# A change to a kernel

A Trainium2 kernel in Tile for eight cores. Each change is traced through the code before it is run; then its result is given, and at the end why.

## The inputs

From the reference program:

~~~python
D_MODEL = 2048
BATCH = 1
SEQ = 512
DEPTH = 1
CHUNK = 64
D_MIX = D_MODEL
D_LRU = D_MIX // 2
D_POOL = D_MIX - D_LRU
LRU_HEADS = 16
LRU_HEAD_DIM = D_LRU // LRU_HEADS
CONV_WIDTH = 4
LRU_C = 8.0
POOL_WINDOWS = (2, 4, 8, 16)
POOL_GROUPS = len(POOL_WINDOWS)
POOL_GROUP_DIM = D_POOL // POOL_GROUPS
D_FF = ((8 * D_MODEL + 3 * 256 - 1) // (3 * 256)) * 256
N_MOD = 6
EPS = 1e-6
kernel_name = "hybrid_rglru_pool_swiglu_adaln"
_drawn_inputs = setup_float32
def setup_float32(seed: int = 0) -> dict:
    key = jax.random.key(0)
    ks = jax.random.split(key, 24)
    f32 = jnp.float32
    nrm = lambda k, shape, s: jax.random.normal(k, shape, f32) * s
    a0 = jax.random.uniform(ks[12], (DEPTH, D_LRU), f32, 0.9, 0.999)
    s0 = a0 ** (1.0 / LRU_C)
    lam = jnp.log(s0) - jnp.log1p(-s0)
    return {
        "x": nrm(ks[0], (BATCH, SEQ, D_MODEL), 1.0),
        "c": nrm(ks[1], (BATCH, D_MODEL), 1.0),
        "w_ada": nrm(ks[2], (DEPTH, D_MODEL, N_MOD * D_MODEL), 0.5 * D_MODEL ** -0.5),
        "b_ada": nrm(ks[3], (DEPTH, N_MOD * D_MODEL), 0.02),
        "g_norm_mix": 1.0 + nrm(ks[4], (DEPTH, D_MODEL), 0.05),
        "w_in": nrm(ks[5], (DEPTH, D_MODEL, 2 * D_LRU + D_POOL), D_MODEL ** -0.5),
        "w_conv": nrm(ks[6], (DEPTH, CONV_WIDTH, D_LRU), CONV_WIDTH ** -0.5),
        "b_conv": nrm(ks[7], (DEPTH, D_LRU), 0.02),
        "w_rg_a": nrm(ks[8], (DEPTH, LRU_HEADS, LRU_HEAD_DIM, LRU_HEAD_DIM), LRU_HEAD_DIM ** -0.5),
        "b_rg_a": nrm(ks[9], (DEPTH, D_LRU), 0.02),
        "w_rg_i": nrm(ks[10], (DEPTH, LRU_HEADS, LRU_HEAD_DIM, LRU_HEAD_DIM), LRU_HEAD_DIM ** -0.5),
        "b_rg_i": nrm(ks[11], (DEPTH, D_LRU), 0.02),
        "lru_lambda": lam,
        "w_pool": nrm(ks[13], (DEPTH, POOL_GROUPS, POOL_GROUP_DIM, POOL_GROUP_DIM), POOL_GROUP_DIM ** -0.5),
        "ls_pool": 1.0 + nrm(ks[14], (DEPTH, POOL_GROUPS, POOL_GROUP_DIM), 0.1),
        "w_out": nrm(ks[15], (DEPTH, D_MIX, D_MODEL), D_MIX ** -0.5),
        "g_norm_ffn": 1.0 + nrm(ks[16], (DEPTH, D_MODEL), 0.05),
        "w_ffn_gate": nrm(ks[17], (DEPTH, D_MODEL, D_FF), D_MODEL ** -0.5),
        "w_ffn_up": nrm(ks[18], (DEPTH, D_MODEL, D_FF), D_MODEL ** -0.5),
        "w_ffn_down": nrm(ks[19], (DEPTH, D_FF, D_MODEL), D_FF ** -0.5),
        "g_norm_final": 1.0 + nrm(ks[20], (D_MODEL,), 0.05),
    }
def setup_float32(seed=0):
    import zlib
    import numpy as np
    out = dict(_drawn_inputs(seed))
    spreads = {}
    factors = {'g_norm_mix': 3.609,
     'b_conv': 4.122,
     'b_rg_a': 25.373,
     'b_rg_i': 8.0,
     'ls_pool': 2.951,
     'g_norm_ffn': 3.991}
    for name, (base, spread) in spreads.items():
        noise = np.random.default_rng([zlib.crc32(name.encode()), seed]).standard_normal(out[name].shape)
        drawn = base * np.exp(spread * noise) if base else spread * noise
        out[name] = __import__('jax').numpy.asarray(drawn.astype(out[name].dtype))
    for name, factor in factors.items():
        out[name] = (out[name] * factor).astype(out[name].dtype)
    return out
def setup_inputs():
    return {k: jnp.asarray(v).astype(jnp.bfloat16) for k, v in setup_float32(0).items()}
~~~

## The kernel

This version passes the check below.

~~~python
import ml_dtypes
import numpy as np
import concourse.bass as bass
from concourse import mybir
CORES = ("core_a", "core_b", "hbm")
F = mybir.ActivationFunctionType
A = mybir.AluOpType
BF = mybir.dt.bfloat16
F32 = mybir.dt.float32
EPS = 1e-6
def input_shard_spec():
    last = (None, CORES)
    return {
        "g_norm_mix": last,
        "g_norm_ffn": last,
        "w_conv": (None, None, CORES),
        "b_conv": last,
        "b_rg_a": last,
        "b_rg_i": last,
        "lru_lambda": last,
        "w_rg_a": (None, CORES, None, None),
        "w_rg_i": (None, CORES, None, None),
        "w_out": (None, None, CORES),
        "w_ffn_gate": (None, None, CORES),
        "w_ffn_up": (None, None, CORES),
        "w_ffn_down": (None, None, CORES),
        "g_norm_final": (CORES,),
    }
def pool_bands():
    out = np.zeros((8, 128, 272), np.float32)
    s = np.arange(128)[:, None]
    t = np.arange(128)[None, :]
    for r in range(8):
        w = 2 ** (r // 2 + 1)
        inside = (s <= t) & (s > t - w)
        out[r, :, 0:128] = inside / np.minimum(t + 1, w) - (s == t)
        out[r, :, 128:256] = inside / w - (s == t)
        t2 = np.arange(16)[None, :] + 128
        out[r, :, 256:272] = (s > t2 - w) / w
    return out.astype(ml_dtypes.bfloat16)
def kernel(tc, ins, outs):
    nc = tc.nc
    out = outs[0][0]
    T = 256
    K = 1024
    band_dram = nc.inline_tensor(pool_bands(), name="pool_bands")
    ident_dram = nc.inline_tensor(np.eye(128).astype(ml_dtypes.bfloat16), name="ident128")
    dve, act, pe, pool, sp = nc.vector, nc.scalar, nc.tensor, nc.gpsimd, nc.sync
    E = mybir.EngineType
    X = mybir.AxisListType.X
    with tc.sbuf_pool(name="keep", bufs=1) as keep, \
         tc.sbuf_pool(name="r1", bufs=1) as r1, \
         tc.sbuf_pool(name="r2", bufs=1) as r2p, \
         tc.sbuf_pool(name="r3", bufs=1) as r3, \
         tc.sbuf_pool(name="r4", bufs=1) as r4, \
         tc.psum_pool(name="ps", bufs=8) as psp, \
         tc.manual_schedule(engines={E.PE, E.Activation, E.DVE, E.Pool, E.SP}):
        def ps_tile(dtype=F32):
            return psp.tile([128, 512 if dtype == F32 else 1024], dtype, tag="ps", name="ps")
        def kt(shape, dtype, name, bufs=None):
            return keep.tile(shape, dtype, name=name, tag=name, bufs=bufs)
        place = {"xrb": 40 * K, "hst": 40 * K + 2112}
        at = 40 * K + 2112 + 2048
        for n, b in (("xc", 1024), ("gr", 1024), ("gl", 1024), ("tr", 1024), ("ti", 1024), ("a", 1024), ("tn", 1024), ("xcb", 512), ("x1", 1024), ("sq2", 512), ("x1b2", 512)):
            place[n] = at
            at += 2 * b
        place["xn"] = place["tr"]
        def et(shape, dtype, name, bufs=None):
            if name in place:
                return r2p.tile(shape, dtype, name=name, tag=name, bufs=bufs, offset=place[name])
            return kt(shape, dtype, name, bufs)
        st1g = kt([128, 8, 4], F32, "st1g")
        s2g = kt([128, 8, 2], F32, "s2g")
        hg = [r1.tile([128, 8, 2, T], BF, name=f"hg{c}", offset=8 * K * c) for c in range(2)]
        yg = [r2p.tile([128, 8, 2, T], BF, name=f"yg{c}", offset=8 * K * c) for c in range(2)]
        sg = [kt([128, 8, 2], F32, f"sg{c}") for c in range(2)]
        zg = [kt([128, 8, 2, T], BF, f"zg{c}") for c in range(2)]
        def meet(shared, n):
            return tc.collective(replica_groups=[list(range(8))], shared_outs=[t[:] for t in shared], sems=n)
        AG3 = "R p f -> S p R f"
        AG4 = "R p j f -> S p R j f"
        first = meet([st1g, s2g, *hg, *yg, *sg, *zg], 10)
        cc = first.__enter__()
        sems = list(cc.sems)
        def gather(dst, src, pat):
            s = sems.pop(0)
            cc.remote_dma_broadcast_einops(dst[:], src[:], remote_sem=s, repeat=pat)
            cc.wait_inc(s, 16, acquire=[dst[:]])
        DEPTH = 3
        queued = []
        sync_dep = mybir.DependencyInfo(mybir.DependencyClass.Sync, mybir.DependencyReason.DATA)
        def load(o, i):
            d = sp.dma_start(out=o, in_=i)
            if len(queued) >= DEPTH:
                tc.add_manual_dep(d.ins, queued[-DEPTH].ins.name, sync_dep, reason="queue depth")
            queued.append(d)
        wo = r4.tile([128, 16, 256], BF, name="wo", offset=0)
        wov = ins["w_out"][0].rearrange("(k p) m -> p k m", p=128)
        def load_wo(k):
            load(wo[:, k:k + 4, :], wov[:, k:k + 4, :])
        crow = kt([16, 128], BF, "crow")
        prow = kt([20, 128], BF, "prow")
        ident = kt([128, 128], BF, "ident")
        wpl = r3.tile([128, 8, 256], BF, name="wpl", offset=0)
        wplv = ins["w_pool"][0].rearrange("g (h c) d -> c (g h) d", c=128)
        act.dma_start(out=crow[:], in_=ins["c"][0].rearrange("(j p) -> j p", p=128))
        act.dma_start(out=ident[:], in_=ident_dram[:, :])
        act.dma_start(out=wpl[:, 0:4], in_=wplv[:, 0:4])
        pool.dma_start(out=prow[0:4, :], in_=ins["w_conv"][0])
        for i, n in enumerate(("b_conv", "b_rg_a", "b_rg_i", "lru_lambda")):
            (pool if i % 2 else act).dma_start(out=prow[4 + i:5 + i, :], in_=ins[n][:, :])
        act.dma_start(out=prow[8:10, :], in_=ins["g_norm_mix"][0].rearrange("(j p) -> j p", p=128))
        act.dma_start(out=prow[10:12, :], in_=ins["g_norm_ffn"][0].rearrange("(j p) -> j p", p=128))
        pool.dma_start(out=prow[12:20, :], in_=ins["ls_pool"][0].rearrange("g (j p) -> (g j) p", p=128))
        pid = sp.partition_id()
        xs = kt([128, 4, 256], BF, "xs")
        load(xs[:], ins["x"][0].rearrange("(t p) (r m) -> p t r m", p=128, r=8)[:, :, bass.ds(pid, 1), :].rearrange("p t r m -> p t (r m)"))
        badar = kt([6, 256], BF, "badar")
        bview = ins["b_ada"][0].rearrange("(t r m) -> t r m", t=6, r=8)
        sp.dma_start(out=badar[:], in_=bview[:, bass.ds(pid, 1), :].rearrange("t r m -> t (r m)"))
        aview = ins["w_ada"][0].rearrange("(k p) (t r m) -> p k t r m", p=128, t=6, r=8)
        def load_ada(t):
            if t == 5:
                w = kt([128, 16, 256], BF, "ada5")
            else:
                w = r2p.tile([128, 16, 256], BF, name="ada", tag="ada", bufs=3, offset=16 * K)
            for k in range(0, 16, 4):
                load(w[:, k:k + 4, :], aview[:, k:k + 4, t, bass.ds(pid, 1), :].rearrange("p k r m -> p k (r m)"))
            return w
        ada = {1: load_ada(1), 0: load_ada(0)}
        win = [r1.tile([128, 16, 128], BF, name=f"win{c}", offset=16 * K + 4 * K * c) for c in range(3)]
        wiv = ins["w_in"][0].rearrange("(k p) (c r m) -> p k c r m", p=128, c=3, r=8)
        def load_win(c):
            for k in range(0, 16, 4):
                load(win[c][:, k:k + 4, :], wiv[:, k:k + 4, c, bass.ds(pid, 1), :].rearrange("p k r m -> p k (r m)"))
        load_win(0)
        wra = kt([128, 128], BF, "wra")
        wri = kt([128, 128], BF, "wri")
        pool.memset(wra[:], 0.0)
        pool.memset(wri[:], 0.0)
        for h in range(2):
            q = slice(64 * h, 64 * h + 64)
            sp.dma_start(out=wra[q, q], in_=ins["w_rg_a"][0, h])
            sp.dma_start(out=wri[q, q], in_=ins["w_rg_i"][0, h])
        load_win(1)
        band = kt([128, 272], BF, "band")
        sp.dma_start(out=band[:], in_=band_dram[bass.ds(pid, 1), :, :].rearrange("r p t -> p (r t)"))
        load_win(2)
        load_wo(8)
        load_wo(12)
        load(wpl[:, 4:8], wplv[:, 4:8])
        ada[2] = load_ada(2)
        load_wo(0)
        load_wo(4)
        ada[4] = load_ada(4)
        ada[3] = load_ada(3)
        bgt2 = kt([1, 256], BF, "bgt2")
        sp.dma_start(out=bgt2[:], in_=bview[5:6, bass.ds(pid, 1), :].rearrange("t r m -> t (r m)"))
        gfr = kt([1, 256], BF, "gfr")
        sp.dma_start(out=gfr[:], in_=ins["g_norm_final"][:].rearrange("(o m) -> o m", o=1))
        guv = [ins[n][0].rearrange("(k p) f -> p k f", p=128) for n in ("w_ffn_gate", "w_ffn_up")]
        gu = []
        for k in range(0, 16, 2):
            g = r1.tile([128, 2, 1408], BF, name=f"gu{k}", offset=2816 * (14 - k))
            load(g[:, :, 0:704], guv[0][:, k:k + 2, :])
            load(g[:, :, 704:1408], guv[1][:, k:k + 2, :])
            gu += [g[:, 0, :], g[:, 1, :]]
        ada[5] = load_ada(5)
        dn = kt([128, 8, 5, 256], BF, "dn")
        dnh = kt([64, 8, 256], BF, "dnh")
        dv = ins["w_ffn_down"][0].rearrange("(r f) d -> r f d", r=8)
        load(dnh[:], dv[:, 640:704].rearrange("r p d -> p r d"))
        for r in range(8):
            load(dn[:, r], dv[r, 0:640].rearrange("(j p) d -> p j d", p=128))
        ones = kt([128, 128], BF, "ones")
        epst = kt([128, 1], F32, "epst")
        xrb = et([128, 515], F32, "xrb")
        dve.memset(epst[:], EPS)
        dve.memset(ones[:], 1.0)
        dve.memset(xrb[:, 0:3], 0.0)
        warm = kt([128, 1], F32, "warm")
        act.activation(warm[:], epst[:], F.Tanh)
        pt = ps_tile(BF)
        pe.transpose(pt[:, 0:16], crow[:, :], ident[0:16, 0:16])
        pcc = kt([128, 16], F32, "pcc")
        dve.tensor_copy(pcc[:], pt[:, 0:16])
        cth = kt([128, 16], F32, "c_th")
        cact = kt([128, 16], BF, "cact")
        act.activation(cth[:], pcc[:], F.Tanh, scale=0.5)
        dve.scalar_tensor_tensor(cth[:], cth[:], 1.0, pcc[:], op0=A.add, op1=A.mult)
        dve.tensor_scalar(cact[:], cth[:], 0.5, None, op0=A.mult)
        pt = ps_tile(BF)
        for j in range(2):
            pe.transpose(pt[:, 6 * j:6 * j + 6], badar[:, 128 * j:128 * j + 128], ident[0:6, 0:6])
        bada = kt([128, 2, 6], F32, "bada")
        dve.tensor_copy(bada[:].rearrange("p j t -> p (j t)"), pt[:, 0:12])
        pt = ps_tile(BF)
        pe.transpose(pt[:, 0:20], prow[:, :], ident[0:20, 0:20])
        pc = kt([128, 20], F32, "pc")
        dve.tensor_copy(pc[:], pt[:, 0:20])
        wcv = [pc[:, i:i + 1] for i in range(4)]
        bconv, lam = pc[:, 4:5], pc[:, 7:8]
        sm = kt([128, 16], F32, "sm")
        ab, e, w1, d, eq, ls, s4, n4, ha, hi = [sm[:, i:i + 1] for i in range(10)]
        dve.scalar_tensor_tensor(ab, lam, -1.0, lam, op0=A.mult, op1=A.min)
        ssq = kt([128, 4], F32, "ssq")
        junk = kt([128, 256], BF, "junk", bufs=2)
        act.activation(e, ab, F.Exp)
        act.activation(w1, e, F.Ln, bias=1.0)
        for t in range(4):
            dve.scalar_tensor_tensor(junk[:], xs[:, t, :], 1.0, xs[:, t, :], op0=A.mult, op1=A.mult, accum_out=ssq[:, t:t + 1])
        gather(st1g, ssq, AG3)
        xsT = kt([128, 2, 512], BF, "xsT")
        for j in range(2):
            p = ps_tile(BF)
            for t in range(4):
                pe.transpose(p[:, 128 * t:128 * t + 128], xs[:, t, 128 * j:128 * j + 128], ident[:])
            act.activation(xsT[:, j, :], p[:, 0:512], F.Copy)
        def rstd_rows(stat, n):
            r = kt([128, 4], F32, "rrow", bufs=3)
            dve.tensor_reduce(r[:, 0:n], stat[:].rearrange("p r t -> p t r"), axis=X, op=A.add)
            act.activation(r[:, 0:n], r[:, 0:n], F.Sqrt, scale=1.0 / 2048, bias=epst[:])
            dve.reciprocal(r[:, 0:n], r[:, 0:n])
            p = ps_tile()
            for i in range(n):
                g = kt([128, 128], BF, "diag", bufs=4)
                dve.tensor_scalar(g[:], ident[:], r[:, i:i + 1], None, op0=A.mult)
                pe.matmul(p[:, 128 * i:128 * i + 128], ones[:], g[:], start=True, stop=True)
            return p
        mod = kt([128, 2, 6], F32, "mod")
        gs1 = kt([128, 2], F32, "gs1")
        xn = et([128, 2, 512], F32, "xn")
        hb = [kt([128, 2, T], BF, f"hb{c}") for c in range(2)]
        def ada_cols(t):
            p = ps_tile()
            for k4 in range(0, 16, 4):
                for j in range(2):
                    for k in range(k4, k4 + 4):
                        pe.matmul(p[:, j:j + 1], ada[t][:, k, 128 * j:128 * j + 128], cact[:, k:k + 1], start=k == 0 and j == 0, stop=k == 15 and j == 1)
            dve.tensor_tensor(mod[:, :, t], p[:, 0:2], bada[:, :, t], op=A.add)
        def warm_pe(n):
            p = ps_tile()
            for i in range(n):
                pe.matmul(p[:, 0:256], ones[:], xsT[:, 0, 0:256], start=True, stop=True)
        def norm_in(c):
            for j in range(2):
                dve.tensor_tensor(xn[:, j, T * c:T * c + T], xsT[:, j, T * c:T * c + T], rows[:, T * c:T * c + T], op=A.mult)
        def modulate_in(c):
            for j in range(2):
                dve.tensor_scalar(hb[c][:, j, :], xn[:, j, T * c:T * c + T], gs1[:, j:j + 1], mod[:, j, 0:1], op0=A.mult, op1=A.add)
            gather(hg[c], hb[c], AG4)
        ada_cols(1)
        dve.scalar_tensor_tensor(gs1[:], mod[:, :, 1], 1.0, pc[:, 8:10], op0=A.add, op1=A.mult)
        dve.tensor_scalar(d, e, 1.0, -1.0, op0=A.add, op1=A.add)
        dve.tensor_scalar(eq, d, 0.0, None, op0=A.is_equal)
        dve.tensor_tensor(d, d, eq, op=A.add)
        dve.reciprocal(d, d)
        dve.tensor_tensor(w1, w1, d, op=A.mult)
        dve.tensor_tensor(w1, w1, eq, op=A.add)
        dve.tensor_tensor(w1, w1, e, op=A.mult)
        dve.tensor_scalar(ls, lam, 0.0, None, op0=A.min)
        dve.tensor_tensor(ls, ls, w1, op=A.subtract)
        dve.tensor_scalar(s4, ls, 4.0, None, op0=A.mult)
        dve.tensor_scalar(n4, ls, -4.0, None, op0=A.mult)
        dve.tensor_scalar(ha, pc[:, 5:6], 0.5, None, op0=A.mult)
        dve.tensor_scalar(hi, pc[:, 6:7], 0.5, None, op0=A.mult)
        rows = rstd_rows(st1g, 4)
        act.activation(warm[:], epst[:], F.Tanh)
        norm_in(0)
        ada_cols(0)
        modulate_in(0)
        norm_in(1)
        warm_pe(16)
        hst = et([128, 512], F32, "hst")
        xpt = kt([128, 4, 128], BF, "xpt")
        yt = [kt([128, 2, T], BF, f"yt{c}") for c in range(2)]
        def ft(n, dt=F32):
            return et([128, T], dt, n, bufs=2)
        def hk(c, k):
            return hg[c][:, k // 2, k % 2, :]
        def mix(c):
            lo = 3 + T * c
            pr, pg = ps_tile(), ps_tile()
            for k in range(16):
                pe.matmul(pr[:, 0:T], win[0][:, k, :], hk(c, k), start=k == 0, stop=k == 15)
            act.activation(xrb[:, lo:lo + T], pr[:, 0:T], F.Copy)
            xc, xcb = ft("xc"), ft("xcb", BF)
            act.activation(xc[:], pr[:, 0:T], F.Identity, scale=wcv[3], bias=bconv)
            for i in (2, 1, 0):
                dve.scalar_tensor_tensor(xc[:], xrb[:, lo - 3 + i:lo - 3 + i + T], wcv[i], xc[:], op0=A.mult, op1=A.add)
            dve.tensor_copy(xcb[:], xc[:])
            if c == 0:
                modulate_in(1)
            for k in range(16):
                pe.matmul(pg[:, 0:T], win[1][:, k, :], hk(c, k), start=k == 0, stop=k == 15)
            q = ps_tile()
            pe.matmul(q[:, 0:T], wra[:], xcb[:], start=True, stop=True)
            pe.matmul(q[:, T:2 * T], wri[:], xcb[:], start=True, stop=True)
            tr, ti, a, tn, gr, gl = [ft(n) for n in ("tr", "ti", "a", "tn", "gr", "gl")]
            act.activation(gr[:], pg[:, 0:T], F.Copy)
            act.activation(gl[:], gr[:], F.Square)
            pool.tensor_scalar(gl[:], gl[:], 0.044715 * 0.7978845608028654, 0.7978845608028654, op0=A.mult, op1=A.add)
            pool.tensor_tensor(gl[:], gl[:], gr[:], op=A.mult)
            act.activation(tr[:], q[:, 0:T], F.Tanh, scale=0.5, bias=ha)
            act.activation(a[:], tr[:], F.Exp, scale=s4, bias=s4)
            act.activation(tn[:], tr[:], F.Tanh, scale=n4, bias=n4)
            act.activation(ti[:], q[:, T:2 * T], F.Tanh, scale=0.5, bias=hi)
            act.activation(gl[:], gl[:], F.Tanh)
            dve.tensor_tensor(tr[:], a[:], a[:], op=A.mult)
            dve.scalar_tensor_tensor(tn[:], tr[:], 1.0, tn[:], op0=A.add, op1=A.mult)
            dve.scalar_tensor_tensor(ti[:], ti[:], 1.0, xc[:], op0=A.add, op1=A.mult)
            act.activation(tn[:], tn[:], F.Sqrt, scale=0.25)
            if c:
                fold_pool()
            for t in (2 * c, 2 * c + 1):
                p = ps_tile()
                for k in range(16):
                    pe.matmul(p[:, 0:128], hk(c, k)[:, 128 * (t % 2):128 * (t % 2) + 128], win[2][:, k, :], start=k == 0, stop=k == 15)
                act.activation(xpt[:, t, :], p[:, 0:128], F.Copy)
            dve.scalar_tensor_tensor(gl[:], gl[:], 1.0, gr[:], op0=A.add, op1=A.mult)
            dve.tensor_tensor(ti[:], ti[:], tn[:], op=A.mult)
            init = 0.0 if c == 0 else hst[:, T - 1:T]
            dve.tensor_tensor_scan(hst[:, T * c:T * c + T], a[:], ti[:], init, A.mult, A.add)
            dve.scalar_tensor_tensor(yt[c][:, 0, :], hst[:, T * c:T * c + T], 0.5, gl[:], op0=A.mult, op1=A.mult)
            p = ps_tile()
            for t in (2 * c, 2 * c + 1):
                b0 = 0 if t == 0 else 128
                o = 128 * (t % 2)
                pe.matmul(p[:, o:o + 128], xpt[:, t, :], band[:, b0:b0 + 128], start=True, stop=t == 0)
                if t:
                    pe.matmul(p[:, o:o + 16], xpt[:, t - 1, :], band[:, 256:272], start=False, stop=True)
            dve.tensor_copy(yt[c][:, 1, :], p[:, 0:T])
            gather(yg[c], yt[c], AG4)
            if c == 0:
                act.activation(warm[:], epst[:], F.Tanh)
        wpT = r3.tile([128, 4, 2, 256], BF, name="wpT", offset=4 * K)
        w2 = kt([128, 8, 256], BF, "w2")
        def fold_pool():
            for g in range(4):
                p = ps_tile(BF)
                for dt in range(2):
                    for h in range(2):
                        pe.transpose(p[:, 256 * dt + 128 * h:256 * dt + 128 * h + 128], wpl[:, 2 * g + h, 128 * dt:128 * dt + 128], ident[:])
                for dt in range(2):
                    dve.tensor_scalar(wpT[:, g, dt, :], p[:, 256 * dt:256 * dt + 256], pc[:, 12 + 2 * g + dt:13 + 2 * g + dt], None, op0=A.mult)
            for g in range(4):
                p = ps_tile()
                for h in range(2):
                    for dt in range(2):
                        pe.matmul(p[:, 256 * h:256 * h + 256], wpT[:, g, dt, 128 * h:128 * h + 128], wo[:, 8 + 2 * g + dt, :], start=dt == 0, stop=dt == 1)
                act.activation(w2[:, 2 * g:2 * g + 2, :].rearrange("p h m -> p (h m)"), p[:, 0:512], F.Copy)
        mix(0)
        mix(1)
        x1k = kt([128, 4, 256], BF, "x1k")
        gs2 = kt([128, 2], F32, "gs2")
        sh2 = kt([128, 2], F32, "sh2")
        def out_matmuls(c):
            p = ps_tile()
            for half, w in ((1, w2), (0, wo)):
                for j in range(2):
                    for r in range(8):
                        pe.matmul(p[:, T * j:T * j + T], w[:, r, 128 * j:128 * j + 128], yg[c][:, r, half, :], start=half == 1 and j == 0 and r == 0, stop=half == 0 and j == 1 and r == 7)
            return p
        def out_stats(c, p):
            x1 = []
            st = kt([128, 2], F32, f"st{c}")
            s = et([128, 2, T], BF, "sq2", bufs=1)
            for j in range(2):
                x = et([128, T], F32, "x1", bufs=2)
                dve.scalar_tensor_tensor(x[:], p[:, T * j:T * j + T], mod[:, j, 2:3], xsT[:, j, T * c:T * c + T], op0=A.mult, op1=A.add)
                act.activation(s[:, j, :], x[:], F.Square)
                x1.append(x)
            p = ps_tile()
            for i in range(2):
                for j in range(2):
                    pe.matmul(p[:, i:i + 1], s[:, j, 128 * i:128 * i + 128], ones[:, 0:1], start=j == 0, stop=j == 1)
            dve.tensor_copy(st[:], p[:, 0:2])
            gather(sg[c], st, AG3)
            return x1
        def out_gather(c, x1):
            z = kt([128, 2, T], BF, f"z{c}")
            for j in range(2):
                dve.tensor_scalar(z[:, j, :], x1[j][:], gs2[:, j:j + 1], None, op0=A.mult)
            gather(zg[c], z, AG4)
        def out_tokens(c, x1):
            b = et([128, 2, T], BF, "x1b2", bufs=1)
            for j in range(2):
                act.activation(b[:, j, :], x1[j][:], F.Copy)
            p = ps_tile(BF)
            for i in range(2):
                for j in range(2):
                    pe.transpose(p[:, 256 * i + 128 * j:256 * i + 128 * j + 128], b[:, j, 128 * i:128 * i + 128], ident[:])
            act.activation(x1k[:, 2 * c:2 * c + 2, :].rearrange("p t m -> p (t m)"), p[:, 0:512], F.Copy)
        cb = r3.tile([128, 16, 128], BF, name="cb", offset=0)
        for k in range(16):
            pool.tensor_scalar(cb[:, k, :], ones[:], cact[:, k:k + 1], None, op0=A.mult)
        ada_cols(2)
        po = out_matmuls(0)
        ada_cols(4)
        dve.scalar_tensor_tensor(gs2[:], mod[:, :, 4], 1.0, pc[:, 10:12], op0=A.add, op1=A.mult)
        x1 = out_stats(0, po)
        out_gather(0, x1)
        out_tokens(0, x1)
        ada_cols(3)
        dve.tensor_copy(sh2[:], mod[:, :, 3])
        gather(s2g, sh2, AG3)
        po = out_matmuls(1)
        x1 = out_stats(1, po)
        out_gather(1, x1)
        out_tokens(1, x1)
        warm_pe(16)
        def norm_rows(c):
            p = rstd_rows(sg[c], 2)
            rb = kt([128, T], BF, f"rb{c}")
            act.activation(rb[:], p[:, 0:T], F.Copy)
            return rb
        def norm_tile(c, k, rb):
            h = zg[c][:, k // 2, k % 2, :]
            dve.tensor_tensor(h, h, rb[:], op=A.mult)
            dve.tensor_scalar(h, h, s2g[:, k // 2, k % 2:k % 2 + 1], None, op0=A.add)
        def gu_w(k, m):
            return gu[k][:, 128 * m:128 * m + 128]
        def zk(c, k):
            return zg[c][:, k // 2, k % 2, :]
        rb = norm_rows(0)
        acc = [ps_tile() for _ in range(6)]
        def acc_half(m):
            return acc[m][:, 0:T] if m < 6 else acc[m - 6][:, T:2 * T]
        for k in range(16):
            norm_tile(0, k, rb)
            for m in (5, 0, 6, 1, 7, 2, 8, 3, 9, 4, 10):
                pe.matmul(acc_half(m), gu_w(k, m), zk(0, k), start=k == 0 and m < 6, stop=k == 15 and m >= 5)
        first.__exit__(None, None, None)
        rb1 = norm_rows(1)
        for k in range(16):
            norm_tile(1, k, rb1)
        act.activation(warm[:], epst[:], F.Silu)
        gt2 = kt([128, 256], F32, "gt2")
        gfb = kt([128, 256], F32, "gfb")
        def gt2_rows():
            p = ps_tile()
            for k in range(16):
                pe.matmul(p[:, 0:256], cb[:, k, :], ada[5][:, k, :], start=k == 0, stop=False)
            pe.matmul(p[:, 0:256], ones[0:1, :], bgt2[:], start=False, stop=True)
            pe.matmul(p[:, 256:512], ones[0:1, :], gfr[:], start=True, stop=True)
            dve.tensor_copy(gt2[:], p[:, 0:256])
            dve.tensor_copy(gfb[:], p[:, 256:512])
        fh, fg = [], []
        for c, o in ((0, 16 * K), (1, 0)):
            fh.append(r2p.tile([64, 8, T], BF, name=f"fh{c}", offset=o))
            fg.append([r2p.tile([128, 8, T], BF, name=f"fg{c}_{j}", offset=(o + 4 * K * (j + 1)) if c == 0 or j < 3 else 4 * K * (10 + j - 3)) for j in range(5)])
        og = [r2p.tile([128, 8, 256], BF, name=f"og{t}", offset=48 * K + 4 * K * t) for t in range(4)]
        osg = [kt([128, 8, 1], F32, f"osg{t}") for t in range(4)]
        second = meet([*fg[0], *fg[1], *fh, *og, *osg], 20)
        cc = second.__enter__()
        sems = list(cc.sems)
        def gate_silu(pgate, n=128):
            g = keep.tile([n, T], BF, name="fsil", tag=f"fsil{n}", bufs=3 if n == 128 else 1)
            act.activation(g[:], pgate, F.Silu)
            return g
        def multiply(c, j, g, lo, hi):
            n = 64 if j == 5 else 128
            f = keep.tile([n, T], BF, name="fo", tag="fo", bufs=3)
            dve.tensor_tensor(f[0:64, :], g[0:64, :], lo[64:128, :], op=A.mult)
            if j < 5:
                dve.tensor_tensor(f[64:128, :], g[64:128, :], hi[0:64, :], op=A.mult)
            gather(fh[c] if j == 5 else fg[c][j], f, AG3)
        g5 = gate_silu(acc[5][0:64, 0:T], 64)
        for j in range(5):
            g = gate_silu(acc[j][:, 0:T])
            multiply(0, j, g, acc[5][:, 0:T] if j == 0 else acc[j - 1][:, T:2 * T], acc[j][:, T:2 * T])
        multiply(0, 5, g5, acc[4][:, T:2 * T], None)
        prev = None
        for j in (5, 0, 1, 2, 3, 4):
            p = ps_tile()
            for h, m in ((0, 5),) if j == 5 else ((0, j), (1, 6 + j)):
                for k in range(16):
                    pe.matmul(p[:, T * h:T * h + T], gu_w(k, m), zk(1, k), start=k == 0, stop=k == 15)
            if j == 5:
                g5 = gate_silu(p[0:64, 0:T], 64)
                prev = p[:, 0:T]
            else:
                g = gate_silu(p[:, 0:T])
                multiply(1, j, g, prev, p[:, T:2 * T])
                prev = p[:, T:2 * T]
            if j == 2:
                gt2_rows()
        multiply(1, 5, g5, prev, None)
        act.activation(warm[:], epst[:], F.Sqrt)
        def down(t):
            c, i = t // 2, t % 2
            ts = slice(128 * i, 128 * i + 128)
            p = ps_tile()
            n = 0
            for j in (0, 1, 2, 3, 4, 5):
                for r in range(8):
                    lhs = fh[c][:, r, ts] if j == 5 else fg[c][j][:, r, ts]
                    rhs = dnh[:, r, :] if j == 5 else dn[:, r, j, :]
                    pe.matmul(p[:, 0:256], lhs, rhs, start=n == 0, stop=n == 47)
                    n += 1
            x2 = kt([128, 256], F32, "x2", bufs=2)
            dve.tensor_tensor(x2[:], p[:, 0:256], gt2[:], op=A.mult)
            dve.tensor_tensor(x2[:], x2[:], x1k[:, t, :], op=A.add)
            s = kt([128, 1], F32, f"fs{t}")
            act.activation(junk[:], x2[:], F.Square, accum_out=s[:])
            o = kt([128, 256], BF, "ot", bufs=2)
            dve.tensor_tensor(o[:], x2[:], gfb[:], op=A.mult)
            gather(osg[t], s, AG3)
            gather(og[t], o, AG3)
        def final(t):
            r = kt([128, 1], F32, f"fr{t}")
            dve.tensor_reduce(r[:], osg[t][:].rearrange("p r o -> p (o r)"), axis=X, op=A.add)
            act.activation(r[:], r[:], F.Sqrt, scale=1.0 / 2048, bias=epst[:])
            dve.reciprocal(r[:], r[:])
            o = r4.tile([128, 2048], BF, name="ofin", tag="ofin", bufs=2, offset=0)
            src = og[t][:].rearrange("p r m -> p (r m)")
            dve.tensor_scalar(o[:, 0:1280], src[:, 0:1280], r[:], None, op0=A.mult)
            act.activation(o[:, 1280:2048], src[:, 1280:2048], F.Copy, scale=r[:])
            sp.dma_start(out=out[128 * t:128 * t + 128, :], in_=o[:])
        for t in range(4):
            down(t)
            if t:
                final(t - 1)
        final(3)
        second.__exit__(None, None, None)
~~~

## The check

Each version is built for the chip and then run in the instruction-level simulator with its race detector on. The run must end, and the outputs must be finite and agree with the reference within bounds. A version can fail by a data race, a semaphore race, a deadlock, NaN or inf, wrong values, a read of memory that it has not written, or a refusal by the build. The simulator fills memory that was never written with NaN and refuses most reads of bytes that still belong to an earlier tile. Tile gives a tile its slot at its first write; tiles of one tag take their slots in the order in which the code first writes them, while other ready work may be reordered; a deadlock over slots is found when the kernel is built.

## Change 1, to the kernel above

~~~diff
--- before.py
+++ after.py
@@ -61,10 +61,10 @@
             return keep.tile(shape, dtype, name=name, tag=name, bufs=bufs)
         place = {"xrb": 40 * K, "hst": 40 * K + 2112}
         at = 40 * K + 2112 + 2048
-        for n, b in (("xc", 1024), ("gr", 1024), ("gl", 1024), ("tr", 1024), ("ti", 1024), ("a", 1024), ("tn", 1024), ("xcb", 512), ("x1", 1024), ("sq2", 512), ("x1b2", 512)):
+        for n, b in (("xc", 1024), ("gr", 1024), ("gl", 1024), ("tr", 1024), ("ti", 1024), ("a", 1024), ("tn", 1024), ("xcb", 512), ("sq2", 512), ("x1b2", 512)):
             place[n] = at
             at += 2 * b
-        place["xn"] = place["tr"]
+        place["x1"] = place["xc"]
         def et(shape, dtype, name, bufs=None):
             if name in place:
                 return r2p.tile(shape, dtype, name=name, tag=name, bufs=bufs, offset=place[name])
@@ -86,14 +86,18 @@
             s = sems.pop(0)
             cc.remote_dma_broadcast_einops(dst[:], src[:], remote_sem=s, repeat=pat)
             cc.wait_inc(s, 16, acquire=[dst[:]])
-        DEPTH = 3
+        QUEUE = 2.6
         queued = []
         sync_dep = mybir.DependencyInfo(mybir.DependencyClass.Sync, mybir.DependencyReason.DATA)
-        def load(o, i):
+        def load(o, i, us=0.76):
             d = sp.dma_start(out=o, in_=i)
-            if len(queued) >= DEPTH:
-                tc.add_manual_dep(d.ins, queued[-DEPTH].ins.name, sync_dep, reason="queue depth")
-            queued.append(d)
+            ahead = 0.0
+            for q, t in reversed(queued):
+                if ahead >= QUEUE:
+                    tc.add_manual_dep(d.ins, q.ins.name, sync_dep, reason="queue depth")
+                    break
+                ahead += t
+            queued.append((d, us))
         wo = r4.tile([128, 16, 256], BF, name="wo", offset=0)
         wov = ins["w_out"][0].rearrange("(k p) m -> p k m", p=128)
         def load_wo(k):
@@ -105,13 +109,24 @@
         wplv = ins["w_pool"][0].rearrange("g (h c) d -> c (g h) d", c=128)
         act.dma_start(out=crow[:], in_=ins["c"][0].rearrange("(j p) -> j p", p=128))
         act.dma_start(out=ident[:], in_=ident_dram[:, :])
-        act.dma_start(out=wpl[:, 0:4], in_=wplv[:, 0:4])
+        epst = kt([128, 1], F32, "epst")
+        warm = kt([128, 1], F32, "warm")
+        dve.memset(epst[:], EPS)
+        act.activation(warm[:], epst[:], F.Tanh)
         pool.dma_start(out=prow[0:4, :], in_=ins["w_conv"][0])
         for i, n in enumerate(("b_conv", "b_rg_a", "b_rg_i", "lru_lambda")):
             (pool if i % 2 else act).dma_start(out=prow[4 + i:5 + i, :], in_=ins[n][:, :])
         act.dma_start(out=prow[8:10, :], in_=ins["g_norm_mix"][0].rearrange("(j p) -> j p", p=128))
         act.dma_start(out=prow[10:12, :], in_=ins["g_norm_ffn"][0].rearrange("(j p) -> j p", p=128))
         pool.dma_start(out=prow[12:20, :], in_=ins["ls_pool"][0].rearrange("g (j p) -> (g j) p", p=128))
+        wra = kt([128, 128], BF, "wra")
+        wri = kt([128, 128], BF, "wri")
+        pool.memset(wra[:], 0.0)
+        pool.memset(wri[:], 0.0)
+        for h in range(2):
+            q = slice(64 * h, 64 * h + 64)
+            pool.dma_start(out=wra[q, q], in_=ins["w_rg_a"][0, h])
+            pool.dma_start(out=wri[q, q], in_=ins["w_rg_i"][0, h])
         pid = sp.partition_id()
         xs = kt([128, 4, 256], BF, "xs")
         load(xs[:], ins["x"][0].rearrange("(t p) (r m) -> p t r m", p=128, r=8)[:, :, bass.ds(pid, 1), :].rearrange("p t r m -> p t (r m)"))
@@ -134,52 +149,40 @@
             for k in range(0, 16, 4):
                 load(win[c][:, k:k + 4, :], wiv[:, k:k + 4, c, bass.ds(pid, 1), :].rearrange("p k r m -> p k (r m)"))
         load_win(0)
-        wra = kt([128, 128], BF, "wra")
-        wri = kt([128, 128], BF, "wri")
-        pool.memset(wra[:], 0.0)
-        pool.memset(wri[:], 0.0)
-        for h in range(2):
-            q = slice(64 * h, 64 * h + 64)
-            sp.dma_start(out=wra[q, q], in_=ins["w_rg_a"][0, h])
-            sp.dma_start(out=wri[q, q], in_=ins["w_rg_i"][0, h])
+        load(wpl[:, 0:4], wplv[:, 0:4])
+        load(wpl[:, 4:8], wplv[:, 4:8])
         load_win(1)
         band = kt([128, 272], BF, "band")
         sp.dma_start(out=band[:], in_=band_dram[bass.ds(pid, 1), :, :].rearrange("r p t -> p (r t)"))
         load_win(2)
         load_wo(8)
         load_wo(12)
-        load(wpl[:, 4:8], wplv[:, 4:8])
         ada[2] = load_ada(2)
         load_wo(0)
         load_wo(4)
         ada[4] = load_ada(4)
         ada[3] = load_ada(3)
-        bgt2 = kt([1, 256], BF, "bgt2")
-        sp.dma_start(out=bgt2[:], in_=bview[5:6, bass.ds(pid, 1), :].rearrange("t r m -> t (r m)"))
         gfr = kt([1, 256], BF, "gfr")
         sp.dma_start(out=gfr[:], in_=ins["g_norm_final"][:].rearrange("(o m) -> o m", o=1))
         guv = [ins[n][0].rearrange("(k p) f -> p k f", p=128) for n in ("w_ffn_gate", "w_ffn_up")]
         gu = []
         for k in range(0, 16, 2):
             g = r1.tile([128, 2, 1408], BF, name=f"gu{k}", offset=2816 * (14 - k))
-            load(g[:, :, 0:704], guv[0][:, k:k + 2, :])
-            load(g[:, :, 704:1408], guv[1][:, k:k + 2, :])
+            load(g[:, :, 0:704], guv[0][:, k:k + 2, :], 1.06)
+            load(g[:, :, 704:1408], guv[1][:, k:k + 2, :], 1.06)
             gu += [g[:, 0, :], g[:, 1, :]]
         ada[5] = load_ada(5)
         dn = kt([128, 8, 5, 256], BF, "dn")
-        dnh = kt([64, 8, 256], BF, "dnh")
+        dnh = kt([128, 4, 256], BF, "dnh")
         dv = ins["w_ffn_down"][0].rearrange("(r f) d -> r f d", r=8)
-        load(dnh[:], dv[:, 640:704].rearrange("r p d -> p r d"))
+        for h in range(2):
+            load(dnh[64 * h:64 * h + 64], dv[h::2, 640:704].rearrange("r p d -> p r d"), 0.4)
         for r in range(8):
             load(dn[:, r], dv[r, 0:640].rearrange("(j p) d -> p j d", p=128))
         ones = kt([128, 128], BF, "ones")
-        epst = kt([128, 1], F32, "epst")
         xrb = et([128, 515], F32, "xrb")
-        dve.memset(epst[:], EPS)
         dve.memset(ones[:], 1.0)
         dve.memset(xrb[:, 0:3], 0.0)
-        warm = kt([128, 1], F32, "warm")
-        act.activation(warm[:], epst[:], F.Tanh)
         pt = ps_tile(BF)
         pe.transpose(pt[:, 0:16], crow[:, :], ident[0:16, 0:16])
         pcc = kt([128, 16], F32, "pcc")
@@ -189,6 +192,17 @@
         act.activation(cth[:], pcc[:], F.Tanh, scale=0.5)
         dve.scalar_tensor_tensor(cth[:], cth[:], 1.0, pcc[:], op0=A.add, op1=A.mult)
         dve.tensor_scalar(cact[:], cth[:], 0.5, None, op0=A.mult)
+        ssq = kt([128, 4], F32, "ssq")
+        junk = kt([128, 256], BF, "junk", bufs=2)
+        for t in range(4):
+            dve.scalar_tensor_tensor(junk[:], xs[:, t, :], 1.0, xs[:, t, :], op0=A.mult, op1=A.mult, accum_out=ssq[:, t:t + 1])
+        gather(st1g, ssq, AG3)
+        xsT = kt([128, 2, 512], BF, "xsT")
+        for j in range(2):
+            p = ps_tile(BF)
+            for t in range(4):
+                pe.transpose(p[:, 128 * t:128 * t + 128], xs[:, t, 128 * j:128 * j + 128], ident[:])
+            act.activation(xsT[:, j, :], p[:, 0:512], F.Copy)
         pt = ps_tile(BF)
         for j in range(2):
             pe.transpose(pt[:, 6 * j:6 * j + 6], badar[:, 128 * j:128 * j + 128], ident[0:6, 0:6])
@@ -203,19 +217,7 @@
         sm = kt([128, 16], F32, "sm")
         ab, e, w1, d, eq, ls, s4, n4, ha, hi = [sm[:, i:i + 1] for i in range(10)]
         dve.scalar_tensor_tensor(ab, lam, -1.0, lam, op0=A.mult, op1=A.min)
-        ssq = kt([128, 4], F32, "ssq")
-        junk = kt([128, 256], BF, "junk", bufs=2)
         act.activation(e, ab, F.Exp)
-        act.activation(w1, e, F.Ln, bias=1.0)
-        for t in range(4):
-            dve.scalar_tensor_tensor(junk[:], xs[:, t, :], 1.0, xs[:, t, :], op0=A.mult, op1=A.mult, accum_out=ssq[:, t:t + 1])
-        gather(st1g, ssq, AG3)
-        xsT = kt([128, 2, 512], BF, "xsT")
-        for j in range(2):
-            p = ps_tile(BF)
-            for t in range(4):
-                pe.transpose(p[:, 128 * t:128 * t + 128], xs[:, t, 128 * j:128 * j + 128], ident[:])
-            act.activation(xsT[:, j, :], p[:, 0:512], F.Copy)
         def rstd_rows(stat, n):
             r = kt([128, 4], F32, "rrow", bufs=3)
             dve.tensor_reduce(r[:, 0:n], stat[:].rearrange("p r t -> p t r"), axis=X, op=A.add)
@@ -229,7 +231,7 @@
             return p
         mod = kt([128, 2, 6], F32, "mod")
         gs1 = kt([128, 2], F32, "gs1")
-        xn = et([128, 2, 512], F32, "xn")
+        xn = r1.tile([128, 2, 512], F32, name="xn", offset=39424)
         hb = [kt([128, 2, T], BF, f"hb{c}") for c in range(2)]
         def ada_cols(t):
             p = ps_tile()
@@ -251,6 +253,13 @@
             gather(hg[c], hb[c], AG4)
         ada_cols(1)
         dve.scalar_tensor_tensor(gs1[:], mod[:, :, 1], 1.0, pc[:, 8:10], op0=A.add, op1=A.mult)
+        rows = rstd_rows(st1g, 4)
+        act.activation(w1, e, F.Ln, bias=1.0)
+        act.activation(warm[:], epst[:], F.Tanh)
+        norm_in(0)
+        ada_cols(0)
+        modulate_in(0)
+        norm_in(1)
         dve.tensor_scalar(d, e, 1.0, -1.0, op0=A.add, op1=A.add)
         dve.tensor_scalar(eq, d, 0.0, None, op0=A.is_equal)
         dve.tensor_tensor(d, d, eq, op=A.add)
@@ -264,12 +273,6 @@
         dve.tensor_scalar(n4, ls, -4.0, None, op0=A.mult)
         dve.tensor_scalar(ha, pc[:, 5:6], 0.5, None, op0=A.mult)
         dve.tensor_scalar(hi, pc[:, 6:7], 0.5, None, op0=A.mult)
-        rows = rstd_rows(st1g, 4)
-        act.activation(warm[:], epst[:], F.Tanh)
-        norm_in(0)
-        ada_cols(0)
-        modulate_in(0)
-        norm_in(1)
         warm_pe(16)
         hst = et([128, 512], F32, "hst")
         xpt = kt([128, 4, 128], BF, "xpt")
@@ -290,7 +293,7 @@
                 dve.scalar_tensor_tensor(xc[:], xrb[:, lo - 3 + i:lo - 3 + i + T], wcv[i], xc[:], op0=A.mult, op1=A.add)
             dve.tensor_copy(xcb[:], xc[:])
             if c == 0:
-                modulate_in(1)
+                fold_scale()
             for k in range(16):
                 pe.matmul(pg[:, 0:T], win[1][:, k, :], hk(c, k), start=k == 0, stop=k == 15)
             q = ps_tile()
@@ -309,9 +312,9 @@
             dve.tensor_tensor(tr[:], a[:], a[:], op=A.mult)
             dve.scalar_tensor_tensor(tn[:], tr[:], 1.0, tn[:], op0=A.add, op1=A.mult)
             dve.scalar_tensor_tensor(ti[:], ti[:], 1.0, xc[:], op0=A.add, op1=A.mult)
+            if c == 0:
+                modulate_in(1)
             act.activation(tn[:], tn[:], F.Sqrt, scale=0.25)
-            if c:
-                fold_pool()
             for t in (2 * c, 2 * c + 1):
                 p = ps_tile()
                 for k in range(16):
@@ -333,9 +336,10 @@
             gather(yg[c], yt[c], AG4)
             if c == 0:
                 act.activation(warm[:], epst[:], F.Tanh)
+                fold_pool()
         wpT = r3.tile([128, 4, 2, 256], BF, name="wpT", offset=4 * K)
         w2 = kt([128, 8, 256], BF, "w2")
-        def fold_pool():
+        def fold_scale():
             for g in range(4):
                 p = ps_tile(BF)
                 for dt in range(2):
@@ -343,6 +347,7 @@
                         pe.transpose(p[:, 256 * dt + 128 * h:256 * dt + 128 * h + 128], wpl[:, 2 * g + h, 128 * dt:128 * dt + 128], ident[:])
                 for dt in range(2):
                     dve.tensor_scalar(wpT[:, g, dt, :], p[:, 256 * dt:256 * dt + 256], pc[:, 12 + 2 * g + dt:13 + 2 * g + dt], None, op0=A.mult)
+        def fold_pool():
             for g in range(4):
                 p = ps_tile()
                 for h in range(2):
@@ -354,19 +359,19 @@
         x1k = kt([128, 4, 256], BF, "x1k")
         gs2 = kt([128, 2], F32, "gs2")
         sh2 = kt([128, 2], F32, "sh2")
-        def out_matmuls(c):
-            p = ps_tile()
-            for half, w in ((1, w2), (0, wo)):
-                for j in range(2):
+        def out_matmuls(c, cols, p=None):
+            p = p or ps_tile()
+            for j in cols:
+                for half, w in ((1, w2), (0, wo)):
                     for r in range(8):
-                        pe.matmul(p[:, T * j:T * j + T], w[:, r, 128 * j:128 * j + 128], yg[c][:, r, half, :], start=half == 1 and j == 0 and r == 0, stop=half == 0 and j == 1 and r == 7)
+                        pe.matmul(p[:, T * j:T * j + T], w[:, r, 128 * j:128 * j + 128], yg[c][:, r, half, :], start=half == 1 and r == 0, stop=half == 0 and r == 7)
             return p
         def out_stats(c, p):
             x1 = []
             st = kt([128, 2], F32, f"st{c}")
             s = et([128, 2, T], BF, "sq2", bufs=1)
             for j in range(2):
-                x = et([128, T], F32, "x1", bufs=2)
+                x = et([128, T], F32, "x1", bufs=4)
                 dve.scalar_tensor_tensor(x[:], p[:, T * j:T * j + T], mod[:, j, 2:3], xsT[:, j, T * c:T * c + T], op0=A.mult, op1=A.add)
                 act.activation(s[:, j, :], x[:], F.Square)
                 x1.append(x)
@@ -391,24 +396,6 @@
                 for j in range(2):
                     pe.transpose(p[:, 256 * i + 128 * j:256 * i + 128 * j + 128], b[:, j, 128 * i:128 * i + 128], ident[:])
             act.activation(x1k[:, 2 * c:2 * c + 2, :].rearrange("p t m -> p (t m)"), p[:, 0:512], F.Copy)
-        cb = r3.tile([128, 16, 128], BF, name="cb", offset=0)
-        for k in range(16):
-            pool.tensor_scalar(cb[:, k, :], ones[:], cact[:, k:k + 1], None, op0=A.mult)
-        ada_cols(2)
-        po = out_matmuls(0)
-        ada_cols(4)
-        dve.scalar_tensor_tensor(gs2[:], mod[:, :, 4], 1.0, pc[:, 10:12], op0=A.add, op1=A.mult)
-        x1 = out_stats(0, po)
-        out_gather(0, x1)
-        out_tokens(0, x1)
-        ada_cols(3)
-        dve.tensor_copy(sh2[:], mod[:, :, 3])
-        gather(s2g, sh2, AG3)
-        po = out_matmuls(1)
-        x1 = out_stats(1, po)
-        out_gather(1, x1)
-        out_tokens(1, x1)
-        warm_pe(16)
         def norm_rows(c):
             p = rstd_rows(sg[c], 2)
             rb = kt([128, T], BF, f"rb{c}")
@@ -422,36 +409,62 @@
             return gu[k][:, 128 * m:128 * m + 128]
         def zk(c, k):
             return zg[c][:, k // 2, k % 2, :]
+        ada_cols(2)
+        po = out_matmuls(0, (0, 1))
+        ada_cols(4)
+        dve.scalar_tensor_tensor(gs2[:], mod[:, :, 4], 1.0, pc[:, 10:12], op0=A.add, op1=A.mult)
+        xa = out_stats(0, po)
+        out_gather(0, xa)
+        ada_cols(3)
+        dve.tensor_copy(sh2[:], mod[:, :, 3])
+        gather(s2g, sh2, AG3)
+        po = out_matmuls(1, (0,))
         rb = norm_rows(0)
+        out_matmuls(1, (1,), po)
+        for k in range(4):
+            norm_tile(0, k, rb)
+        xb = out_stats(1, po)
+        out_gather(1, xb)
+        for k in range(4, 16):
+            norm_tile(0, k, rb)
+        warm_pe(12)
         acc = [ps_tile() for _ in range(6)]
         def acc_half(m):
             return acc[m][:, 0:T] if m < 6 else acc[m - 6][:, T:2 * T]
         for k in range(16):
-            norm_tile(0, k, rb)
             for m in (5, 0, 6, 1, 7, 2, 8, 3, 9, 4, 10):
                 pe.matmul(acc_half(m), gu_w(k, m), zk(0, k), start=k == 0 and m < 6, stop=k == 15 and m >= 5)
+            if k == 2:
+                out_tokens(0, xa)
+            if k == 3:
+                out_tokens(1, xb)
+            if k == 9:
+                rb1 = norm_rows(1)
+                for kk in range(16):
+                    norm_tile(1, kk, rb1)
         first.__exit__(None, None, None)
-        rb1 = norm_rows(1)
-        for k in range(16):
-            norm_tile(1, k, rb1)
         act.activation(warm[:], epst[:], F.Silu)
         gt2 = kt([128, 256], F32, "gt2")
         gfb = kt([128, 256], F32, "gfb")
         def gt2_rows():
-            p = ps_tile()
-            for k in range(16):
-                pe.matmul(p[:, 0:256], cb[:, k, :], ada[5][:, k, :], start=k == 0, stop=False)
-            pe.matmul(p[:, 0:256], ones[0:1, :], bgt2[:], start=False, stop=True)
+            ada_cols(5)
+            p = ps_tile()
+            for j in range(2):
+                dh, dl = [kt([128, 128], BF, "diag", bufs=4) for _ in range(2)]
+                dve.tensor_scalar(dh[:], ident[:], mod[:, j, 5:6], None, op0=A.mult)
+                dve.scalar_tensor_tensor(dl[:], ident[:], mod[:, j, 5:6], dh[:], op0=A.mult, op1=A.subtract)
+                pe.matmul(p[:, 128 * j:128 * j + 128], ones[:], dh[:], start=True, stop=False)
+                pe.matmul(p[:, 128 * j:128 * j + 128], ones[:], dl[:], start=False, stop=True)
             pe.matmul(p[:, 256:512], ones[0:1, :], gfr[:], start=True, stop=True)
             dve.tensor_copy(gt2[:], p[:, 0:256])
             dve.tensor_copy(gfb[:], p[:, 256:512])
         fh, fg = [], []
         for c, o in ((0, 16 * K), (1, 0)):
-            fh.append(r2p.tile([64, 8, T], BF, name=f"fh{c}", offset=o))
+            fh.append(r2p.tile([128, 8, T], BF, name=f"fh{c}", offset=o))
             fg.append([r2p.tile([128, 8, T], BF, name=f"fg{c}_{j}", offset=(o + 4 * K * (j + 1)) if c == 0 or j < 3 else 4 * K * (10 + j - 3)) for j in range(5)])
         og = [r2p.tile([128, 8, 256], BF, name=f"og{t}", offset=48 * K + 4 * K * t) for t in range(4)]
         osg = [kt([128, 8, 1], F32, f"osg{t}") for t in range(4)]
-        second = meet([*fg[0], *fg[1], *fh, *og, *osg], 20)
+        second = meet([*fg[0], *fg[1], fh[0][0:64], fh[1][0:64], *og, *osg], 20)
         cc = second.__enter__()
         sems = list(cc.sems)
         def gate_silu(pgate, n=128):
@@ -464,7 +477,9 @@
             dve.tensor_tensor(f[0:64, :], g[0:64, :], lo[64:128, :], op=A.mult)
             if j < 5:
                 dve.tensor_tensor(f[64:128, :], g[64:128, :], hi[0:64, :], op=A.mult)
-            gather(fh[c] if j == 5 else fg[c][j], f, AG3)
+            gather(fh[c][0:64] if j == 5 else fg[c][j], f, AG3)
+        def pair_halves(c):
+            dve.tensor_copy(fh[c][64:128, 0:8:2, :], fh[c][0:64, 1:8:2, :])
         g5 = gate_silu(acc[5][0:64, 0:T], 64)
         for j in range(5):
             g = gate_silu(acc[j][:, 0:T])
@@ -485,6 +500,7 @@
                 prev = p[:, T:2 * T]
             if j == 2:
                 gt2_rows()
+                pair_halves(0)
         multiply(1, 5, g5, prev, None)
         act.activation(warm[:], epst[:], F.Sqrt)
         def down(t):
@@ -492,12 +508,14 @@
             ts = slice(128 * i, 128 * i + 128)
             p = ps_tile()
             n = 0
-            for j in (0, 1, 2, 3, 4, 5):
+            for j in range(5):
                 for r in range(8):
-                    lhs = fh[c][:, r, ts] if j == 5 else fg[c][j][:, r, ts]
-                    rhs = dnh[:, r, :] if j == 5 else dn[:, r, j, :]
-                    pe.matmul(p[:, 0:256], lhs, rhs, start=n == 0, stop=n == 47)
+                    pe.matmul(p[:, 0:256], fg[c][j][:, r, ts], dn[:, r, j, :], start=n == 0, stop=False)
                     n += 1
+            for r in range(4):
+                pe.matmul(p[:, 0:256], fh[c][:, 2 * r, ts], dnh[:, r, :], start=False, stop=r == 3)
+            if t:
+                final(t - 1)
             x2 = kt([128, 256], F32, "x2", bufs=2)
             dve.tensor_tensor(x2[:], p[:, 0:256], gt2[:], op=A.mult)
             dve.tensor_tensor(x2[:], x2[:], x1k[:, t, :], op=A.add)
@@ -507,6 +525,8 @@
             dve.tensor_tensor(o[:], x2[:], gfb[:], op=A.mult)
             gather(osg[t], s, AG3)
             gather(og[t], o, AG3)
+            if t == 0:
+                pair_halves(1)
         def final(t):
             r = kt([128, 1], F32, f"fr{t}")
             dve.tensor_reduce(r[:], osg[t][:].rearrange("p r o -> p (o r)"), axis=X, op=A.add)
@@ -519,7 +539,5 @@
             sp.dma_start(out=out[128 * t:128 * t + 128, :], in_=o[:])
         for t in range(4):
             down(t)
-            if t:
-                final(t - 1)
         final(3)
         second.__exit__(None, None, None)
~~~

### Trace

1. The hunks in order.
 - `place`: "x1" leaves the list and aliases "xc"; "xn" leaves r2p; "sq2" and "x1b2" move down.
 - `load`: depth is now counted in estimated µs.
 - `epst`, `warm` and the first Tanh move up; the `wra`/`wri` memsets move up too, and their DMAs go to the Pool queue; both `wpl` halves load on SP before `load_win(1)`; `bgt2` goes.
 - `dnh` becomes [128,4,256].
 - `ssq`, `st1g` gather and `xsT` move ahead of the parameter transposes; Ln moves after `rstd_rows`.
 - `xn` is in r1 at 39424; the lambda arithmetic follows `norm_in(1)`.
 - `fold_pool` splits into `fold_scale` and `fold_pool`; `modulate_in(1)` moves later in `mix(0)`.
 - `out_matmuls` takes columns, `x1` has bufs=4, `cb` goes; the output and norm phases are reordered around `acc`.
 - `gt2_rows` is built from diagonals.
 - `fh` has 128 partitions, `pair_halves` is added, `down` uses four K=128 tail matmuls, and `final(t-1)` sits inside `down(t)`.

2. `load`. With 0.76 each, `ahead` before each older entry is 0, 0.76, 1.52, 2.28, 3.04, so the fifth load back gets the dependency. Entries are `(d, us)` tuples unpacked as `q, t`. Every edge points to an earlier SP instruction, so no cycle comes from it.

3. r2p layout. `at` starts at 45120; seven 2048-byte entries (xc, gr, gl, tr, ti, a, tn) end at 59456; xcb ends at 60480, sq2 at 61504, x1b2 at 62528. Four `x1` tiles take 45120..49216, over both xc and both gr buffers. Is xc or gr still live? The first `x1` write is in `out_stats(0)`, after DVE's last reads of xc and gr in `mix(1)`; Tile waits for their releases. `xa` takes two buffers and `xb` two, so keeping `xa` until k == 2 starves nothing. `og[0]` at 49152 and `fg1_4` at 45056 overlap `x1`, but they enter with `second`, after `out_tokens(1, xb)`.

4. `xn` in r1 covers 39424..43520. `gu0` has offset 2816*14 = 39424 and 5632 bytes, so they overlap, and the load of `gu0` is written earlier in the code than `norm_in(0)`. Could `gu0` take the bytes first? Then `xn` would wait for the gate matmuls and the build would find a deadlock. Among the SP loads before gu0 the order is ada1, ada0, win, wo 8..15, ada2, wo 0..7, ada4, ada3. The `ada` tag has three buffers: ada4 needs ada1's release and ada3 needs ada0's, which takes `ada_cols(0)`'s 32 matmuls. On PE those follow the `rstd_rows(st1g, 4)` matmuls, and these alone release `norm_in(0)`, DVE's next work. gu0 must also follow ada3's four loads. The margin is the 32 matmuls plus the SP issues and queue-depth waits. That is no strict edge from `xn` to gu0, but the claim order is clear. Once `xn` holds the bytes, gu0 waits for `modulate_in(1)` in `mix(0)`, which needs nothing from gu0 or later SP loads.

5. Why `xn` had to leave `tr`: `modulate_in(1)` now follows the `tr`, `ti` and `tn` work of `mix(0)`. At the old place, `tr` would wait for `xn`. The new address removes that cycle.

6. Early parameters. `epst` is memset by DVE before ACT's Tanh reads it. The memsets of `wra`/`wri` precede their DMAs, with tracked write-after-write dependencies. `w1` is written by Ln before DVE reads it; s4, n4, ha and hi are ready before `mix(0)`.

7. Pool folding. `fold_scale` reads all eight `wpl` slices, both loaded before `load_win(1)`. Its results `wpT` lie at 4K..8K of r3, clear of `wpl` at 0..4K. `fold_pool` at the end of `mix(0)` needs wo 8..15, loaded before ada2, and ada2 uses the free third buffer. No wait returns to `mix(1)`. The functions are defined before `mix(0)` is called.

8. `out_matmuls`. For c=1, column half 0 runs 16 matmuls, start at half=1, r=0, stop at half=0, r=7; half 1 then starts in the same bank. Does that start damage half 0? The Trainium skill's PSUM page states that `first_mm` clears the bits over the bank, not the data, and half 0 adds nothing more. `norm_rows(0)` between them uses another bank.

9. Gather semaphores. `first` has st1g, hg0, hg1, yg0, yg1, sg0, zg0, s2g, sg1, zg1: ten pops for ten. Each is taken once, in the same order on all cores. `norm_rows(0)` waits for sg0, and `norm_tile` for zg0 and s2g, all sent before those waits. sg1 and zg1 are sent before k == 9.

10. PSUM count. `acc` holds six banks across the loop. `out_tokens(0)` takes one, `out_tokens(1)` one, `norm_rows(1)` one: nine tiles for eight banks. Does the third block? Slots come from a free pool; the token tiles are released after the ACT copy into `x1k`, which depends only on transposes earlier in PE order. Two banks therefore serve all three. The second x1b2 write waits only for the first transposes.

11. `gt2_rows`. `badar` row 5 and `bada` column 5 were already filled, so `ada_cols(5)` writes `mod[:, :, 5]`, with ada5 in keep. `dh` is the bf16 diagonal, and `dl` is the fp32 product minus `dh`, so their sum restores nearly fp32 precision. Four diag tiles fit four buffers. Groups 0, 1 and gfr close before the next start clears bits, and their data stays. Both SBUF inputs of `dl` start at partition 0, so the two-quadrant hazard is absent.

12. `dnh` and `fh`. h=0 puts ranks 0, 2, 4, 6 in partitions 0..63; h=1 puts ranks 1, 3, 5, 7 in 64..127. `pair_halves` copies slot 1 of the lower half to slot 0 of the upper, up to 7 to 6. At r=0 the matmul pairs ranks 0 and 1, at r=2 ranks 4 and 5, at r=3 ranks 6 and 7. Unwritten upper odd slots are never read, because `fh[c][:, 2 * r, ts]` is even only. The copy has one input and aligned 64-partition ranges; `dnh` is full.

13. `fh` in time. `pair_halves(0)` follows the acquire of the c=0 j=5 gather; `pair_halves(1)` ends `down(0)`, before `down(2)` reads it. Remote writes touch only 0..63, the declared part of `shared_outs`. Whether the collective accepts a partial tile is decided by unseen lines; slicing an AP again is used with `gu` too. The semaphore count in `second` stays 12 + 8 = 20.

14. `down` and `final`. Start at n=0, then 39 more, four tail matmuls, stop at r=3. `final(t-1)` waits for gathers sent in `down(t-1)`, on every core, so there is no cross-core cycle. t=1..3 call finals 0..2, then `final(3)`. `ofin` fills `wo`'s 8192 bytes after its release. The space in keep shrinks.

15. Weighing. No wrong index, missing writer or count mismatch was found. The riskiest access is `xn` over gu0; it closes through ada3's wait for `ada_cols(0)`, which follows `rows` on PE. Second is the partial `fh` share. The forecast is a pass, with a build-time slot deadlock as the main alternative.

Verdict before the run: it passes the check (chance of passing: 77 in 100).

### Result

The version deadlocked.

~~~text
concourse.bass_interp.DeadlockException: Deadlock detected!
Tile xn_299 (needed by I-356, InstTensorTensor from kernel.py::249) is waiting for a slot of tag 'offset=39424 bytes=4096 bufs=1 align_bytes=32' of pool 'r1' (bufs=1); live tiles on the bytes of that tag's free slots: gu0_210.
Tile gu4_216 (needed by I-217, InstDMACopy from kernel.py::93) is waiting for a slot of tag 'offset=28160 bytes=5632 bufs=1 align_bytes=32' of pool 'r1' (bufs=1); live tiles on the bytes of that tag's free slots: win2_172.
If tiles on the same bytes must be live at the same time, give one of them other bytes, for example with offset= or a larger ring window.
Core 0, ins I-218, InstDMACopy from kernel.py::93 deadlocked waiting for instruction I-217, InstDMACopy from kernel.py::93 to start in instruction I-218
Core 0, ins I-220, InstDMACopy from kernel.py::93 deadlocked waiting for instruction I-218, InstDMACopy from kernel.py::93 to start in instruction I-220
Core 0, ins I-227, InstDMACopy from kernel.py::93 deadlocked waiting for instruction I-221, InstDMACopy from kernels/tile_own_30f65a93f92
~~~

## Trying a fix

The message has I-356, the multiply in `norm_in`, waiting to place `xn_299` at 39424 in `r1` while `gu0_210` is live there. `gu0` covers 39424 to 45056, and its loads stand before `norm_in(0)`. Of overlapping offset tiles, first writes keep program order, so `xn` waits for the gate and up matmuls, which need the output of `modulate_in` through `hg`: a cycle. SP timing never enters. I-217, `gu4`, waits at 28160 for `win2`, live until `mix(1)`; that is a consequence. The cut list adds nothing needed. The `xn` line sets it off. A repair needs 4096 bytes without an earlier-written tile, outside `tr`. `r2p` at `60 * K` qualifies: `xcb` ends at 60480, while `sq2`, `x1b2` and `og3` come later. No other offset tile shows the slip.

~~~diff
--- before.py
+++ after.py
@@ -232,5 +232,5 @@
         mod = kt([128, 2, 6], F32, "mod")
         gs1 = kt([128, 2], F32, "gs1")
-        xn = r1.tile([128, 2, 512], F32, name="xn", offset=39424)
+        xn = r2p.tile([128, 2, 512], F32, name="xn", offset=60 * K)
         hb = [kt([128, 2, T], BF, f"hb{c}") for c in range(2)]
         def ada_cols(t):
~~~

`xn` now covers 61440 to 65536, inside the extent that `og3` already gives `r2p`, so no space is added. Nothing written before it uses those bytes. `sq2`, `x1b2` and `og3` wait for `modulate_in(1)` in `mix(0)`, which needs none of them. `gu0` becomes free to load early. The remaining risk is a fault hidden by the deadlock, chiefly the half-shared `fh` tiles or PSUM slots around `acc`. Chance of passing: 82 in 100.

The patched version passed the check.

The pass confirms that the new address removes the ring, and the half-shared `fh` tiles and the bank count, named as risks, brought no failure. The patched version was not run on a chip. The patch cures the fault for the check, with no added space in `r2p`, and keeps the rest of the change. Free bytes are not the only repair: an earlier-written tile on the bytes of `xn` does no harm if its last use can finish before `xn` is written, that is, if it neither needs `xn` nor stands on its engine behind work that waits for `xn`. The `gu` loads could also be written after `norm_in(1)`, which would tie `gu0` to `modulate_in(1)`; no run tested that.

## Why change 1 failed

The rule that decides the case comes from how Tile places tiles by offset. Where such tiles overlap, the order of first writes in the code is kept, and each later tile waits for the last use of the earlier ones. Before the change `xn` lay in `r2p` on the bytes of `tr` and `ti`. Both are first written in `mix`, after `norm_in`, so they waited for `xn`.

On a chip. The build stops while the instructions are being ordered, so no program exists and nothing reaches a chip.

The trace in hindsight. Step 4 went wrong. It found the overlap, saw that the `gu0` load is written before `norm_in(0)`, and named the exact deadlock. It then treated the claim as a race in time, counted 32 matmuls as a margin, and closed with "the claim order is clear".

The claim order was clear, but the other way round: it follows the code, so `gu0` came first. The wait of `ada3` for `ada_cols(0)` delays the `gu0` load on SP, yet it cannot put `xn` ahead of it on the shared bytes. "Once `xn` holds the bytes" describes a state that this version cannot reach.

Step 15 repeats the error in "it closes through ada3's wait for `ada_cols(0)`". It did rank a slot deadlock found at build time as the main alternative. The byte sums of steps 3 and 4 recount correctly, and the patched version rests on those of step 3.

To carry over. When a tile is moved onto bytes that a prefetched weight tile also covers, compare where the code first writes each of them. If the prefetch is written first, the short-lived tile waits for the last use of the weights, and an estimated time margin changes nothing. If that last use needs the short-lived tile, the build deadlocks.
